# A change to a kernel

A Trainium2 kernel in raw Bass. Each change is traced through the code before it is run; then its result is given, and at the end why.

## The inputs

From the reference program:

~~~python
D_MODEL = 1024
BATCH = 1
SEQ = 1024
DEPTH = 2
DEC_BATCH = 8
DEC_SEQ = 1
PAST_LEN = 4096
PAGE_SIZE = 128
N_MIXERS = 2
N_CONV_LAYERS = (DEPTH + 1) // 2
N_ATTN_LAYERS = DEPTH // 2
CONV_WIDTH = 3
N_HEADS = 8
QK_NOPE_DIM = 128
QK_ROPE_DIM = 64
V_HEAD_DIM = 128
Q_LORA_RANK = 384
KV_LORA_RANK = 256
D_FF = 2816
ROPE_THETA = 10000.0
RMS_EPS = 1e-6
Q_BLOCK = 128
N_MOD = 6
ATTN_SCALE = (QK_NOPE_DIM + QK_ROPE_DIM) ** -0.5
kernel_name = 'hybrid_shortconv_mla_convffn_step'
~~~

The reference program's inputs, by name, type and shape:

~~~text
x_prompt: float32 [1, 1024, 1024]
x_sample: float32 [8, 1, 1024]
cache_kv_latent: float32 [1, 320, 128, 256]
cache_k_rope: float32 [1, 320, 128, 64]
state_mixconv: float32 [1, 8, 2, 1024]
state_ffnconv: float32 [2, 8, 2, 2816]
page_table: int32 [8, 32]
c_prompt: float32 [1, 1024]
c_sample: float32 [8, 1024]
mod_w: float32 [2, 1024, 6144]
mod_b: float32 [2, 6144]
norm_mix_pre: float32 [2, 1024]
norm_mix_post: float32 [2, 1024]
norm_ffn_pre: float32 [2, 1024]
norm_ffn_post: float32 [2, 1024]
sc_w_in: float32 [1, 1024, 3072]
sc_conv_w: float32 [1, 3, 1024]
sc_w_out: float32 [1, 1024, 1024]
mla_w_qa: float32 [1, 1024, 384]
mla_qa_norm: float32 [1, 384]
mla_w_qb: float32 [1, 384, 1536]
mla_w_kva: float32 [1, 1024, 320]
mla_kv_norm: float32 [1, 256]
mla_w_kvb: float32 [1, 256, 2048]
mla_w_o: float32 [1, 1024, 1024]
ffn_w_in: float32 [2, 1024, 5632]
ffn_conv_w: float32 [2, 3, 2816]
ffn_conv_b: float32 [2, 2816]
ffn_w_out: float32 [2, 2816, 1024]
~~~

## The kernel

This version passes the check below. Parts that the changes do not touch are left out, as marked.

~~~python
from contextlib import ExitStack, contextmanager
import numpy as np
import concourse.bass as bass
from concourse import mybir
F32 = mybir.dt.float32
F32R = mybir.dt.float32r
BF16 = mybir.dt.bfloat16
I32 = mybir.dt.int32
ALU = mybir.AluOpType
ACT = mybir.ActivationFunctionType
AX = mybir.AxisListType
P = 128
D = 1024
KD = D // P
TP = 1024
NS = 8
T = TP + NS
KT_TOK = TP // P
F = 2816
KF = F // P
UC, NU = T // 3, 3
PL = TP - (NU - 1) * UC
RB = UC // 4
H = 8
DN, DR, DV = 128, 64, 128
# ... lines 26 to 30 left out
EPS = 1e-6
SCALE = float(DN + DR) ** -0.5
NEG = -1e30
# ... lines 34 to 40 stand in the diff
    def __init__(self, slot, done, before, kt, loads):
        self.slot, self.done, self.before, self.kt, self.loads = slot, done, before, kt, loads
def block_plan():
    last, loads = [0] * 9, [0] * 9
    blocks, first = [], {}
    def add(stage, slots, kts, dmas=None):
        first[stage] = len(blocks)
        for n, (s, kt) in enumerate(zip(slots, kts)):
            loads[s] += 16 * (dmas[n] if dmas else 1)
            blocks.append(Block(s, len(blocks) + 1, last[s], kt, loads[s]))
            last[s] = len(blocks)
    resident = [5, 6, 7, 8, 0, 1, 2, 3]
    after = [4, 5] + [n % 5 for n in range(2 * KF - 2 + NU * KD * len(PARTS22))]
# ... lines 54 to 63 left out
class Tally:
    def __init__(self, n=0):
        self.n, self.loops = n, []
    def __call__(self, more=0):
        value = self.n + more
        for i, per in self.loops:
            value = i * per + value
        return value
    def add(self, k=1):
        self.n += k
def wait(eng, sem, value):
    if isinstance(value, int) and value <= 0:
        return
    eng.wait_ge(sem, value)
@contextmanager
def loop(eng, trips, per):
    entry = {t: t.n for t in per}
    with eng.Fori(0, trips) as i:
        for t, k in per.items():
            t.loops.append((i, k))
        yield i
    for t, k in per.items():
        assert t.n - entry[t] == k, (t.n - entry[t], k)
        t.n += (trips - 1) * k
        t.loops.pop()
def build(nc, ins, outs):
# ... lines 90 to 98 left out
        at = room[0]
# ... lines 100 to 102 left out
    def at(name, shape, off, dt=F32):
        assert name not in names
        names.add(name)
        return nc.alloc_sbuf_tensor_at(name, shape, dt, offset=off, align_bytes=8)
    T4, U4 = T * 4, UC * 4
    WB = KD * P * 4
    A_H = arena(2 * KD * T4)
    A_U = arena(38528)
    A_W = arena(4 * 2 * WB)
    A_A = arena(2 * KF * U4)
    A_C = arena(11136)
    A_S = arena(2752)
    assert room[0] <= nc.sbuf_usable_end, (room[0], nc.sbuf_usable_end)
    A_M, A_MW, A_MA = A_U, A_U + KD * T4, A_U + KD * T4 + 9 * WB
    xT = at("xT", [P, KD, T], A_U)
# ... lines 118 to 133 left out
    off = A_U + 2 * KD * U4 + 2 * WB
# ... lines 135 to 138 left out
    def small(name, shape, dt=F32):
        n = int(np.prod(shape[1:])) * (2 if dt == BF16 else 4)
        off = c0[0]
        c0[0] += (n + 31) // 32 * 32
        assert c0[0] <= A_S, name
        return at(name, shape, off, dt)
    modv = small("modv", [P, 2 * MODS * KD, MLANES])
    vec = small("vec", [P, 4, P])
    ident = small("ident", [P, P])
# ... lines 148 to 150 left out
    prev_mix = small("prev_mix", [P, KD, NS])
    prev_ffn = small("prev_ffn", [P, 2, KF, NS])
    sqx = [small("sqx0", [P, UC]), at("sqx1", [P, UC], A_S)]
    ss_x = at("ss_x", [P, UC], A_S + U4)
    tmp_s = small("tmp_s", [P, KD, NS])
    root_t = small("root_t", [P, 3, 4 * NU])
# ... lines 157 to 187 stand in the diff
    qn_hi = at("qn_hi", [P, KQ, T], A_M + KQ * T4, F32R)
    sqm = [at(f"sqm{i}", [P, T], A_M + (2 * KQ + i) * T4) for i in range(2)]
    kvbV = at("kvbV", [P, KC, H, DV], A_M + 2 * KQ * T4)
    kno = at("kno", [P, H, TP], A_M)
    v_sb = at("v_sb", [P, H, KT_TOK, DV], A_H)
    qno = at("qno", [P, H, T], A_H + KT_TOK * D * 4)
    assert KT_TOK * D * 4 + H * T4 <= 2 * KD * T4
    wn_hi = at("wn_hi", [P, KQ, H, DN], A_MW, F32R)
    off = slots_at[1]
# ... lines 197 to 203 left out
    off = A_MW
# ... lines 205 to 216 left out
    off = A_A + KQ * H * (DN + DR) * 4
    assert A_A - A_MA + KQ * H * (DN + DR) * 4 + 3 * T4 <= H * T4
    rsm = at("rsm", [P, T], off)
    off = A_MA
# ... lines 221 to 230 left out
    off = A_S
# ... lines 232 to 250 left out
    off = A_MW + KC * KTB + KTB // 2
# ... lines 252 to 255 left out
    off = kT_at[1] + KC * KTB + KTB // 2
# ... lines 257 to 263 left out
    off = (off + 31) // 32 * 32
# ... lines 265 to 267 left out
    with ExitStack() as ctx:
        ps = ctx.enter_context(nc.psum_tensor("ps", [P, 8, 512], F32))
        def bank(b):
            return ps[:, b, :]
        def upset(s):
            return ps[:, 3 * s:3 * s + NU, 0:UC]
        rs, stat_b = ps[:, 2, 0:UC], ps[0:RB, 2, UC:UC + 4]
        def chunked(ap):
            return ap.rearrange("p (c n) -> p c n", c=NU)
        def sem(name):
# ... lines 278 to 289 stand in the diff
        a_e, mul_done, conv_done, act_done = sem("a_e"), sem("mul_done"), sem("conv_done"), sem("act_done")
        g_ready, g_out = sem("g_ready"), [sem("g_out0"), sem("g_out1")]
# ... lines 292 to 295 left out
        so_added, sx_ready, sx_added = sem("so_added"), sem("sx_ready"), sem("sx_added")
        stat_ready, var_ready, root_ready = sem("stat_ready"), sem("var_ready"), sem("root_ready")
        inv_ready, rs_ready, invm_ready, rsm_ready = sem("inv_ready"), sem("rs_ready"), sem("invm_ready"), sem("rsm_ready")
        xc_in, t_done, x_new, x_out = sem("xc_in"), sem("t_done"), sem("x_new"), sem("x_out")
        u_ready, hh_ready, h_ready = sem("u_ready"), sem("hh_ready"), sem("h_ready")
# ... lines 301 to 341 left out
        def up_cols(c):
            return slice(c * UC, (c + 1) * UC)
        def ring(j):
            return bank(3 + j % 5)
        def kt_part(m, j):
# ... lines 347 to 352 stand in the diff
        AL0 = {"so": 0, "d0": 2, "op": 8, "d1": 11}
        def parts_of(d):
# ... lines 355 to 407 left out
        def _(sp):
            def load(n, src):
                k = blocks[n]
                wait(sp, w_done, k.before)
# ... lines 412 to 419 stand in the diff
            vrows(0, 123, kv_norm.rearrange("l (m p) -> (l m) p", p=P))
            for n, v in enumerate((n_mix_pre, n_mix_post, n_ffn_pre, n_ffn_post)):
                vrows(1, 16 * n, v.rearrange("l (m p) -> (l m) p", p=P))
            vrows(1, 64, ffn_conv_b.rearrange("l (m p) -> (l m) p", p=P))
            for l in range(2):
# ... lines 425 to 441 stand in the diff
                if d % 2 == 0:
                    for m in range(KD):
                        load(n + m, src[:, :, m * P:(m + 1) * P])
# ... lines 445 to 450 left out
            def load_ffn(l):
                n = first[f"f{l}"]
                for f in range(KF):
# ... lines 454 to 456 left out
            for f in range(KD):
# ... lines 458 to 466 stand in the diff
            for m in range(KC):
                load(n1 + m, block_cols(w_kva, m * P))
            src = w_kva.rearrange("(k p) m -> p k m", p=P)
            k = blocks[n1 + 2]
            wait(sp, w_done, k.before)
# ... lines 472 to 475 left out
            sp.wait_ge(h_ready, 3 * NU)
            sp.dma_start(wq_raw[:].rearrange("p k h n -> p k (h n)"), w_qb.rearrange("(k p) m -> p k m", p=P)
                         ).then_inc(wq_in, 16)
            for g in range(2):
                sp.dma_start(tabC[g * DR:(g + 1) * DR, :], rope_tab[0:DR, :]).then_inc(tab_in, 16)
                sp.dma_start(tabS[g * DR:g * DR + DR // 2, :], rope_tab[DR + DR // 2:P, :]).then_inc(tab_in, 16)
                sp.dma_start(tabS[g * DR + DR // 2:(g + 1) * DR, :], rope_tab[DR:DR + DR // 2, :]).then_inc(tab_in, 16)
# ... lines 483 to 485 left out
            sp.wait_ge(qn_r, NU)
# ... lines 487 to 508 left out
        def _(pool):
# ... lines 510 to 554 left out
            def down_moves(d):
# ... lines 556 to 566 left out
                pool.wait_ge(h_ready, NU * (d + 1) + 1)
# ... lines 568 to 572 left out
                store_x(d, 1)
# ... lines 574 to 580 stand in the diff
            load_act(0, 0)
            load_act(0, 1)
            store_tail(D, mix_p, mix_s[:, 1, :], 2)
# ... lines 584 to 637 left out
            for c in range(NU):
                for t0, n in y_tiles(c):
                    pool.wait_ge(yt_ea, yt + 1)
                    pool.wait_ge(yt_ed, yt + 1)
                    dst = y_sample if t0 == PL and c == NU - 1 else y_prompt[c * UC + t0:c * UC + t0 + n, :]
# ... lines 643 to 653 left out
            pool.wait_ge(state_out, 16 * 3)
# ... lines 655 to 657 left out
        def _(act):
            split = [0]
            def hi_to(n):
                while split[0] <= min(n, len(blocks) - 1):
                    k = blocks[split[0]]
                    act.wait_ge(raw_ready[k.slot], k.loads)
                    act.activation(w_hi[k.slot][:, 0:k.kt, :], w_raw[k.slot][:, 0:k.kt, :], ACT.Copy
                                   ).then_inc(hi_ready, 1)
                    split[0] += 1
# ... lines 667 to 692 stand in the diff
            def square_x(j, m, src, tiles):
                wait(act, x_new, KD * j + m + 1 - KD * NU if j >= NU else 0)
                wait(act, sx_added, 7 * j + max(1, m - 2) if m >= 2 else 7 * j - 1 + m)
                act.activation(tiles[m % 2][:], src[:, m, :], ACT.Square).then_inc(sx_ready, 1)
            def h_round(j, m, u, b):
                c = j % NU
                act.wait_ge(u_ready, KD * j + m + 1)
                if m == 0 and c == NU - 1:
                    act.activation(h_hi[:, :, TP:T], u[:, :, PL:UC], ACT.Copy)
                n = UC if c < NU - 1 else PL
                act.activation(h_hi[:, m, c * UC:c * UC + n], u[:, m, 0:n], ACT.Identity, bias=b[:, m, 0:1]
# ... lines 704 to 717 stand in the diff
                v, n = o_ready(d, c, m)
                act.wait_ge(v, n)
                i = KD * c + m
                if i == 0 and d != 2:
                    stage = ("sc", "f0", None, "f1")[d]
                    act.wait_ge(tail_out, 32 * (d + 1 if d < 2 else 3))
                    for u in range(2):
                        act.wait_ge(g_out[u], 8 * (UP0[stage] + (KF if d else KD)))
# ... lines 726 to 728 left out
                wait(act, so_added, k + max(1, m - 2) if m >= 2 else k - 1 + m)
# ... lines 730 to 732 left out
            def act_hi_group(d, i):
                c, k0, k1 = groups_of(d)[i]
                g = AL0[DOWN[d]] + i
                hi, _, raw = act_at(d, c, k0, k1)
# ... lines 737 to 740 left out
            def down8(d):
# ... lines 742 to 744 left out
                B = mod(l, 3)
# ... lines 746 to 790 left out
            def down22(d):
# ... lines 792 to 795 left out
                B = mod(1, 0)
# ... lines 797 to 842 left out
            def gate_hi(stage, f, dst):
                act.wait_ge(g_ready, UP0[stage] + f + 1)
                act.activation(dst[:, f, :], g_sb[f % 2][:, 0:UC], ACT.Copy).then_inc(gh_ready, 1)
            def conv_in(stage, f, n, parity):
                k = blocks[n]
                act.wait_ge(w_done, k.done)
                wait(act, conv_done, UP0[stage] + f)
                act.activation(chunked(a_sb[:, 2:2 + T]), upset(parity), ACT.Copy).then_inc(a_e, 1)
            hi_to(2)
            for f in range(KD):
                b = first["sc"] + 3 * f
                hi_to(b + 4)
                if f == 0:
# ... lines 856 to 863 stand in the diff
                act.preload_act_table(ACT.Silu)
                stage, n0 = f"f{l}", first[f"f{l}"]
                for f in range(KF):
                    b = n0 + 2 * f
                    hi_to(b + 3)
# ... lines 869 to 878 left out
            def square_root_m(n, k):
                act.wait_ge(varm_ready, n)
                act.activation(t_root[:, 0:k], t_var[:, 0:k], ACT.Sqrt).then_inc(rootm_ready, 1)
# ... lines 882 to 937 left out
            def vk_out(j, dst):
                act.wait_ge(vk_mm, j + 1)
                src = ring(j) if len(dst.shape) == 2 else ring(j).rearrange("p (h n) -> p h n", n=DV)
# ... lines 941 to 1022 left out
            act.activation(ovs[:], bank(0)[:, 0:H * NS].rearrange("p (h b) -> p h b", h=H), ACT.Copy).then_inc(ov_e, 1)
# ... lines 1024 to 1027 left out
        def _(dve):
            steps = Tally()
            split = [0]
            def step(ins):
                ins.then_inc(dve_step, 1)
                steps.add()
            def settle():
                dve.wait_ge(dve_step, steps())
            def lo_to(n):
                while split[0] <= min(n, len(blocks) - 1):
                    k = blocks[split[0]]
                    dve.wait_ge(hi_ready, k.done)
                    dve.tensor_tensor(w_lo[k.slot][:, 0:k.kt, :], w_raw[k.slot][:, 0:k.kt, :],
                                      w_hi[k.slot][:, 0:k.kt, :].bitcast(F32), ALU.subtract
                                      ).then_inc(w_ready, 1)
# ... lines 1043 to 1090 stand in the diff
                step(dve.tensor_tensor(w, dst, v, ALU.mult))
# ... lines 1092 to 1098 stand in the diff
                dve.wait_ge(root_ready, q)
                newton(4, inv_ready)
            def rs_in(q):
                dve.wait_ge(rs_ready, q)
            def add_squares(n, m, dst, tiles, sem_):
                wait(dve, sem_, n + m - 1)
                dve.tensor_tensor(dst[:], (tiles[0] if m == 1 else dst)[:], tiles[m % 2][:], ALU.add).then_inc(sem_, 1)
            def add_x(j, m, tiles):
                dve.wait_ge(sx_ready, KD * j + m + 1)
                add_squares(7 * j, m, ss_x, tiles, sx_added)
            def add_o(d, c, m):
# ... lines 1110 to 1128 stand in the diff
            def h_low(j, u, B, ms):
                c = j % NU
                n = UC if c < NU - 1 else PL
                for m in ms:
# ... lines 1133 to 1138 left out
                    if m == KD - 1:
                        ins.then_inc(h_ready, 1)
# ... lines 1141 to 1149 left out
            def scale_tiles(d, c, G, ms):
                n = UC if c < NU - 1 else PL
                t = 24 * d + KD * c
                for m in ms:
                    dve.scalar_tensor_tensor(o_sb[:, m, 0:n], o_sb[:, m, 0:n], G[:, m, 0:1], rs[:, 0:n],
                                             ALU.mult, ALU.mult).then_inc(t_done, 1)
                dve.wait_ge(xc_in, 16 * (NU * d + c + 1))
# ... lines 1157 to 1169 stand in the diff
            def act_lo_group(d, i):
                c, k0, k1 = groups_of(d)[i]
# ... lines 1172 to 1178 left out
            def down8(d, kt, t0):
                b, l, j0 = first[DOWN[d]], d // 2, NU * (d + 1)
                G, A, B = mod(l, 2), mod(l, 4), mod(l, 3)
# ... lines 1182 to 1236 left out
            def down22(d, t0):
# ... lines 1238 to 1240 left out
                G, A, B = mod(l, 5), mod(1, 1), mod(1, 0)
# ... lines 1242 to 1315 left out
            def gate(stage, f, n, parity):
                k = blocks[n]
                dve.wait_ge(w_done, k.done)
                wait(dve, g_out[f % 2], 8 * UP0[stage] + 16 * (f // 2))
                dve.tensor_tensor(chunked(g_sb[f % 2][:]), chunked(y_sb[:]), upset(parity), ALU.mult).then_inc(g_ready, 1)
# ... lines 1321 to 1324 left out
            def conv_start(h):
                dve.wait_ge(h_ready, h)
# ... lines 1327 to 1331 left out
            for f in range(KD):
                b = first["sc"] + 3 * f
                if f:
                    gate("sc", f - 1, b - 1, 1 - f % 2)
# ... lines 1336 to 1341 stand in the diff
                dve.tensor_tensor(chunked(a_sb[:, 2:2 + T]), chunked(a_sb[:, 2:2 + T]), upset(1 - f % 2), ALU.mult
                                  ).then_inc(mul_done, 1)
                lo_to(b + 5)
# ... lines 1345 to 1350 stand in the diff
            dve.sem_inc(tail_ready, 1)
            gate_low("sc", KD - 1, act8_hi, act8_lo)
            down8(0, KD, 0)
            def up(l):
                stage, n0 = f"f{l}", first[f"f{l}"]
                conv_start(NU * (2 * l + 2))
                for f in range(KF):
                    b = n0 + 2 * f
                    if f:
                        dve.wait_ge(act_done, l * KF + f)
# ... lines 1361 to 1367 left out
                dve.wait_ge(act_done, l * KF + KF)
                gate(stage, KF - 1, first[f"d{l}"] - 1, 1)
                dve.wait_ge(g_ready, UP0[stage] + KF)
# ... lines 1371 to 1542 left out
            dve.sem_inc(cmb_dve, 1)
# ... lines 1544 to 1549 left out
            dve.sem_inc(cmb_dve, 1)
# ... lines 1551 to 1557 left out
        def _(pe):
# ... lines 1559 to 1626 stand in the diff
                                    skip_group_check=True)
                return ins
            def spread(out, k0):
                for t in range(4):
# ... lines 1631 to 1636 stand in the diff
                token_sums(stat_b, ss_x).then_inc(stat_ready, 1)
            def stat_o(q, d, c):
                pe.wait_ge(so_added, 7 * (NU * d + c + 1))
                wait(pe, var_ready, q - 1)
                token_sums(stat_b, ss_o).then_inc(stat_ready, 1)
            def spread_x(q, d, c):
                pe.wait_ge(inv_ready, q)
                pe.wait_ge(t_done, 24 * d + KD * (c + 1))
                spread(rs, 0).then_inc(rs_ready, 1)
            def spread_o(q, d, c):
                pe.wait_ge(inv_ready, q)
                if d < 3 or c == 0:
                    pe.wait_ge(u_ready, KD * (NU * (d + 1) + c))
                else:
                    pe.wait_ge(t_done, 24 * d + KD * c)
# ... lines 1652 to 1662 stand in the diff
                    pe.matmul(o, w_hi[k.slot][:, t, :], h_hi[:, t, up_cols(c)], start=t == 0, stop=False)
                    pe.matmul(o, w_hi[k.slot][:, t, :], h_lo[:, t, up_cols(c)], start=False, stop=False)
                    ins = pe.matmul(o, w_lo[k.slot][:, t, :], h_hi[:, t, up_cols(c)], start=False, stop=t == KD - 1)
# ... lines 1666 to 1675 left out
            def out_tile(d, c, m, between):
# ... lines 1677 to 1681 left out
                for n, (k0, k1) in enumerate(parts):
# ... lines 1683 to 1691 left out
                    hi, lo, _ = act_at(d, c, k0, k1)
# ... lines 1693 to 1747 left out
            def ahead(d, a, v):
                h = NU * (d + 1)
                pe.wait_ge(h_ready, h + 2)
                wait(pe, o_e, 24 * d + 16 + 4)
# ... lines 1752 to 1757 left out
                pe.wait_ge(h_ready, h + 3)
# ... lines 1759 to 1761 left out
            for c in range(NU):
# ... lines 1763 to 1778 stand in the diff
                ahead(2 * l, b, b + 1)
                for f in range(1, KF):
# ... lines 1781 to 1790 left out
            def spread_m(n):
# ... lines 1792 to 1795 left out
                else:
                    pe.wait_ge(lat_r, 1)
                    wait(pe, qn_t, n - 3)
# ... lines 1799 to 1913 left out
            def scores(n):
# ... lines 1915 to 1922 left out
                for b in range(i // 4 + 1):
# ... lines 1924 to 1926 left out
                    if b == i // 4:
                        pe.matmul(out[:, k1 - P:k1], ident_b[:], mask_b[:], start=False, stop=False,
                                  skip_group_check=True)
# ... lines 1930 to 1977 left out
            def decode_scores(m):
# ... lines 1979 to 1984 left out
                for k in range(KC):
                    for g in range(4):
                        pe.matmul(rows(g), qlat[:, k, b, :], kT[z][k][:, g * 512:(g + 1) * 512], start=k == 0, stop=False,
                                  skip_group_check=True)
# ... lines 1989 to 2036 left out
            for k in range(KC):
                o = bank(3)[:, k * NS * H:(k + 1) * NS * H]
                pe.matmul(o, lat_row[:, k * P:(k + 1) * P], e_diag[:].rearrange("p b h -> p (b h)"), start=True, stop=False,
                          skip_group_check=True)
# ... lines 2041 to 2063 left out
def rope_table():
    half = DR // 2
# ... lines 2066 to 2070 left out
def kernel(**inputs):
# ... lines 2072 to 2074 left out
    arrays, ins, outs = {}, [], []
    for name in _INS:
# ... lines 2077 to 2082 left out
        ins.append(nc.dram_tensor(f"in_{name}", a.shape, mybir.dt.from_np(a.dtype), kind="ExternalInput").ap())
    arrays["in_rope"] = rope_table()
    ins.append(nc.dram_tensor("in_rope", (P, T), F32, kind="ExternalInput").ap())
    for name, shape in _OUTS:
        outs.append(nc.dram_tensor(f"out_{name}", shape, F32, kind="ExternalOutput").ap())
# ... lines 2088 to 2090 left out
~~~

## The check

Each version is built for the chip and then run in the instruction-level simulator with its race detector on. The run must end, and the outputs must be finite and agree with the reference within bounds. A version can fail by a data race, a semaphore race, a deadlock, NaN or inf, wrong values, a read of memory that it has not written, or a refusal by the build. The simulator fills memory that was never written with NaN and refuses most reads of bytes that still belong to an earlier tile. The race detector takes semaphore waits and drains, with what follows from them, as order. Queue order serves between TensorE's matmuls and transposes, except in the row-tile case below; on another engine it does not order a compute instruction's write after an earlier compute instruction's read, whatever the distance. It also counts as data races, when nothing orders them, two engines on one PSUM bank and 32-partition quadrant, reads included; two matmuls from different row tiles of one tiling mode into one bank and quadrant; and two Pool instructions in which different Q7 cores both read or both write the same 16 partitions, the cores being counted from each operand's start partition. A wait on an engine's compute instruction covers its earlier compute instructions. Most reads of SBUF or PSUM bytes last written under another tensor's name are refused, padding included.

## Change 1, to the kernel above

~~~diff
--- before.py
+++ after.py
@@ -34,7 +34,8 @@
 TAIL = 2 + NS
 MODS = 6
 MLANES = 1 + NS
-MB = 512
+MH = 3 * D
+MG = MH // 8
 PARTS8 = [(0, 8)]
 PARTS22 = [(0, 8), (8, 16), (16, 22)]
 class Block:
@@ -157,31 +158,35 @@
     t_var, t_root, t_inv = root_t[0:RB, 0, :], root_t[0:RB, 1, :], root_t[0:RB, 2, :]
     rows16 = small("rows16", [P, 2 * NS], I32)
     part8 = small("part8", [P, 1], I32)
+    csT = small("csT", [P, KD, MLANES])
     VA, VB = vec[:, 0, :], vec[:, 1, :]
     v_modb, v_scw, v_qan, v_kvn = VA[:, 0:96], VA[:, 96:120], VA[:, 120:123], VA[:, 123:125]
     v_norm = VB[:, 0:64]
     v_cb = VB[:, 64:108]
     x_in = at("x_in", [P, KT_TOK, D], A_H)
-    mod_raw = [at(f"mod_raw{b}", [P, KD, MB], A_H + KT_TOK * D * 4 + b * KD * MB * 4) for b in range(2)]
-    off = A_A
+    mod_raw = [at(f"mod_raw{b}", [P, MH], o + i * MH * 4)
+               for b, (o, i) in enumerate(((A_W, 0), (A_W, 1), (A_H + KT_TOK * D * 4, 0), (A_H + KT_TOK * D * 4, 1)))]
+    mod_late = [at(f"mod_late{b}", [P, MH], A_A + 2 * KD * U4 + b * MH * 4) for b in range(3)]
+    u8 = at("u8", [P, KD, UC], A_A)
+    sqs = [at(f"sqs{i}", [P, UC], A_A + KD * U4 + i * U4) for i in range(2)]
+    off = A_A + KD * U4 + 2 * U4
     xs_in = at("xs_in", [NS, D], off); off += D * 4
     c_in = at("c_in", [MLANES, D], off); off += D * 4
     packs = at("packs", [P, 4, P], off); off += 4 * P * 4
     mix_in = at("mix_in", [2 * NS, D], off); off += D * 4
     ffn_in = at("ffn_in", [2 * NS, 2, F], off); off += 2 * F * 4
     csil = at("csil", [MLANES, D], off); off += D * 4
-    csT = at("csT", [P, KD, MLANES], off); off += 512
     ptmp = at("ptmp", [P, KF, NS], off); off += 1024
-    mrow = [at(f"mrow{i}", [MLANES, MB], off + i * MB * 4) for i in range(2)]; off += 2 * MB * 4
+    mrow = [at("mrow0", [P, 2, MG], off)]; off += 2 * MG * 4
     assert off <= A_A + 2 * KF * U4
-    u8 = at("u8", [P, KD, UC], A_A)
-    sqs = [at(f"sqs{i}", [P, UC], A_A + KD * U4 + i * U4) for i in range(2)]
     off = A_U
     a_sb = at("a_sb", [P, 2 + T], off); off += (2 + T) * 4 + 24
     y_sb = at("y_sb", [P, T], off); off += T4
     g_sb = [at(f"g_sb{i}", [P, T], off + i * T4) for i in range(2)]; off += 2 * T4
     tail = at("tail", [P, KF, TAIL], off); off += KF * TAIL * 4 + 16
     tail_t = at("tail_t", [TAIL, F], A_U)
+    off = (off + 31) // 32 * 32
+    mrow.append(at("mrow1", [P, 2, MG], off)); off += 2 * MG * 4
     assert off <= slots_at[4] and F * 4 <= 3 * T4
     q_raw = at("q_raw", [P, KQ, T], A_M)
     qn_lo = at("qn_lo", [P, KQ, T], A_M, F32R)
@@ -278,12 +283,12 @@
             return ctx.enter_context(nc.semaphore(name))
         const_ready = sem("const_ready")
         vec_in, c_loaded, mix_loaded, ffn_loaded = sem("vec_in"), sem("c_loaded"), sem("mix_loaded"), sem("ffn_loaded")
-        x_loaded, xs_loaded, state_out = sem("x_loaded"), sem("xs_loaded"), sem("state_out")
+        x_loaded, xs_loaded, state_out = [sem("x_loaded0"), sem("x_loaded1")], sem("xs_loaded"), sem("state_out")
         csil_ready = sem("csil_ready")
         setup_t, setup_e = sem("setup_t"), sem("setup_e")
-        xt_t, xt_e = sem("xt_t"), sem("xt_e")
-        mod_loaded = [sem("mod_loaded0"), sem("mod_loaded1")]
-        mod_mm, mrow_e = sem("mod_mm"), sem("mrow_e")
+        xt_t, xt_ea, xt_ed = sem("xt_t"), sem("xt_ea"), sem("xt_ed")
+        mod_loaded = [sem(f"mod_loaded{b}") for b in range(4)]
+        mod_mm, mod_ea, mod_ed = sem("mod_mm"), sem("mod_ea"), sem("mod_ed")
         mod_t, mod_done = sem("mod_t"), sem("mod_done")
         raw_ready = [sem(f"raw_ready{i}") for i in range(9)]
         hi_ready, w_ready, w_done = sem("hi_ready"), sem("w_ready"), sem("w_done")
@@ -347,6 +352,21 @@
             if j < 8:
                 return kT[m % 2][j // 4][:, (j % 4) * 512:(j % 4 + 1) * 512]
             return kTr[m % 2][:, (j - 8) * 512:(j - 7) * 512]
+        def mod_tile(j):
+            if j < KD:
+                return mod_raw[j % 4], j % 4, 16 * (j // 4 + 1)
+            b = (j - KD) % 3
+            return mod_late[b], b, 32 + 16 * ((j - KD) // 3 + 1)
+        def mod_src(j):
+            h, k = j // KD, j % KD
+            return mod_w[h // 2][k * P:(k + 1) * P, h % 2 * MH:(h % 2 + 1) * MH]
+        MOD_STEPS = {p: (KD + 2 * i, KD + 2 * i + 1) for i, p in enumerate((1, 2, 3, 4, 6, 7, 8, 9, 11, 12, 13, 14))}
+        MOD_PART = {j: p for p, js in MOD_STEPS.items() for j in js}
+        MOD_TURN = {5: 1, 10: 2, 15: 3}
+        def modg(h, b):
+            return modv[:, h * 24 + 12 * b:h * 24 + 12 * (b + 1), :].rearrange("p (g i) c -> p i g c", g=4)
+        def modb(h, b):
+            return v_modb[:, h * 24 + 12 * b:h * 24 + 12 * (b + 1)].rearrange("p (g i) -> p i g", g=4)
         blocks, first = block_plan()
         UP0 = {"sc": 0, "f0": KD, "f1": KD + KF}
         DOWN = ["so", "d0", "op", "d1"]
@@ -412,8 +432,23 @@
                 sp.dma_start(w_raw[k.slot][:, 0:k.kt, :], src).then_inc(raw_ready[k.slot], 16)
             def vrows(t, r0, src):
                 sp.dma_start(packs[r0:r0 + src.shape[0], t, :], src).then_inc(vec_in, 16)
+            def load_mod(j):
+                dst, b, _ = mod_tile(j)
+                if KD <= j < KD + 3:
+                    sp.wait_ge(setup_e, 2)
+                if j >= KD + 3:
+                    sp.wait_ge(mod_mm, j - 2)
+                elif 4 <= j < KD:
+                    sp.wait_ge(mod_mm, j - 3)
+                sp.dma_start(dst[:], mod_src(j)).then_inc(mod_loaded[b], 16)
             sp.dma_start(c_in[0:1, :], c_prompt).then_inc(c_loaded, 16)
             sp.dma_start(c_in[1:MLANES, :], c_sample).then_inc(c_loaded, 16)
+            for z in range(2):
+                sp.dma_start(x_in[:, 4 * z:4 * z + 4, :], x_prompt[512 * z:512 * z + 512, :].rearrange("(t p) d -> p t d", p=P)
+                             ).then_inc(x_loaded[z], 16)
+            sp.dma_start(xs_in[:], x_sample).then_inc(xs_loaded, 16)
+            for j in range(4):
+                load_mod(j)
             vrows(0, 0, mod_b.rearrange("l (m p) -> (l m) p", p=P))
             vrows(0, 96, sc_conv_w.rearrange("k (m p) -> (k m) p", p=P))
             vrows(0, 120, qa_norm.rearrange("l (m p) -> (l m) p", p=P))
@@ -425,17 +460,9 @@
                 vrows(2 + l, 0, ffn_conv_w[l].rearrange("k (m p) -> (k m) p", p=P))
             sp.dma_start(mix_in[:], state_mix.rearrange("b k d -> (b k) d")).then_inc(mix_loaded, 16)
             sp.dma_start(ffn_in[:], state_ffn.rearrange("l b k d -> (b k) l d")).then_inc(ffn_loaded, 16)
-            sp.dma_start(x_in[:], x_prompt.rearrange("(t p) d -> p t d", p=P)).then_inc(x_loaded, 16)
-            sp.dma_start(xs_in[:], x_sample).then_inc(xs_loaded, 16)
-            mods = Tally(1)
-            for l in range(2):
-                with loop(sp, MODS, {mods: 2}) as i:
-                    for b in range(2):
-                        c = sp.snap(i * (2 * MB) + b * MB)
-                        sp.wait_ge(mod_mm, mods())
-                        mods.add()
-                        sp.dma_start(mod_raw[b][:], mod_w[l][:, bass.ds(c, MB)].rearrange("(k p) m -> p k m", p=P)
-                                     ).then_inc(mod_loaded[b], 16)
+            for j in range(4, KD):
+                load_mod(j)
+            sp.wait_ge(mod_mm, 6)
             def load_down(d, w):
                 src = w.rearrange("(k p) m -> p k m", p=P)
                 n = first[DOWN[d]]
@@ -458,9 +485,15 @@
                 for u, c in enumerate((D, 2 * D, 0)):
                     n = 3 * f + u
                     if n == 4:
+                        for j in range(KD, KD + 3):
+                            load_mod(j)
                         sp.wait_ge(h_ready, NU)
                         sp.wait_ge(x_saved, 16 * NU)
                     load(n, block_cols(sc_w_in, c + f * P))
+                    for j in range(KD + 3, 4 * KD):
+                        if MOD_PART[j - 3] + 5 == n:
+                            load_mod(j)
+            sp.wait_ge(mod_mm, 4 * KD)
             load_down(0, sc_w_out)
             load_ffn(0)
             n1 = first["m1"]
@@ -574,7 +607,8 @@
                 pool.wait_ge(h_ready, NU * (d + 1) + 2)
                 load_x(d, 2)
                 store_x(d, 2)
-            pool.wait_ge(xt_e, 2 * (KT_TOK + 1))
+            pool.wait_ge(xt_ea, KT_TOK + 1)
+            pool.wait_ge(xt_ed, KT_TOK + 1)
             for c in range(NU):
                 pool.dma_start(x_d[c], xT[:, :, up_cols(c)]).then_inc(x_saved, 16)
             store_g("sc", KD)
@@ -667,26 +701,14 @@
             act.preload_act_table(ACT.Silu)
             act.wait_ge(c_loaded, 32)
             act.activation(csil[:], c_in[:], ACT.Silu).then_inc(csil_ready, 1)
-            n = 0
             for t in range(KT_TOK + 1):
                 w = P if t < KT_TOK else NS
-                for half in range(2):
-                    act.wait_ge(xt_t, n + 1)
-                    act.activation(xT[:, 4 * half:4 * half + 4, t * P:t * P + w],
-                                   bank(5 + n % 3).rearrange("p (k t) -> p k t", k=4)[:, :, 0:w], ACT.Copy
-                                   ).then_inc(xt_e, 1)
-                    n += 1
-            mms, turned = Tally(2), Tally(-2)
-            def mod_evac():
-                for b in range(2):
-                    act.wait_ge(mod_mm, mms(1))
-                    wait(act, mod_t, turned(1))
-                    mms.add()
-                    turned.add()
-                    act.activation(mrow[b][:], bank(b)[0:MLANES, :], ACT.Copy).then_inc(mrow_e, 1)
-            mod_evac()
-            with loop(act, 2 * MODS - 1, {mms: 2, turned: 2}):
-                mod_evac()
+                act.wait_ge(xt_t, 2 * t + 1)
+                act.activation(xT[:, 0:4, t * P:t * P + w], bank(3 + 2 * t % 3).rearrange("p (k t) -> p k t", k=4)[:, :, 0:w],
+                               ACT.Copy).then_inc(xt_ea, 1)
+            def mod_evac(h):
+                act.wait_ge(mod_mm, KD * (h + 1))
+                act.activation(mrow[h > 0][:, 0, :], bank(6)[:, 0:MG], ACT.Copy).then_inc(mod_ea, 1)
             def root(q):
                 act.wait_ge(var_ready, q)
                 act.activation(t_root[:, 0:4], t_var[:, 0:4], ACT.Sqrt).then_inc(root_ready, 1)
@@ -704,14 +726,17 @@
                                ).then_inc(hh_ready, 1)
             def mod(l, kind):
                 return modv[:, (l * MODS + kind) * KD:(l * MODS + kind + 1) * KD, :]
-            act.wait_ge(xt_e, 2 * (KT_TOK + 1))
             act.preload_act_table(ACT.Sqrt)
+            act.wait_ge(xt_ea, KT_TOK + 1)
+            act.wait_ge(xt_ed, KT_TOK + 1)
             for c in range(NU):
                 for m in range(KD):
                     square_x(c, m, xT[:, :, up_cols(c)], sqs)
-                root(c + 1)
-                if c == 0:
-                    hi_to(1)
+            act.wait_ge(var_ready, NU)
+            act.activation(t_root, t_var, ACT.Sqrt).then_inc(root_ready, NU)
+            mod_evac(0)
+            hi_to(1)
+            for c in range(NU):
                 for m in range(KD):
                     h_round(c, m, u8, mod(0, 0))
             def out_tile(d, c, m):
@@ -856,8 +881,14 @@
                     act.wait_ge(x_saved, 16 * NU)
                 else:
                     gate_hi("sc", f - 1, act8_hi)
+                if f == 5:
+                    mod_evac(3)
                 conv_in("sc", f, b, f % 2)
+                if f == 3:
+                    mod_evac(2)
                 hi_to(b + 5)
+                if f == 1:
+                    mod_evac(1)
             gate_hi("sc", KD - 1, act8_hi)
             down8(0)
             def up(l):
@@ -1043,48 +1074,53 @@
                     split[0] += 1
             dve.wait_ge(rows_ready, 1)
             dve.tensor_scalar(part8[:], part8[:], 4, None, ALU.arith_shift_right).then_inc(rows_ready, 1)
+            step(dve.memset(ps[:, 6:8, :], 0.0))
+            settle()
+            dve.sem_inc(setup_e, 1)
             dve.wait_ge(setup_t, 1)
-            for t, r in enumerate((125, 108, 66, 66)):
-                step(dve.tensor_copy(vec[:, t, 0:r], bank(0)[:, t * P:t * P + r]))
-            dve.wait_ge(setup_t, 2)
             dve.tensor_copy(csT[:], bank(1)[:, 0:KD * MLANES].rearrange("p (k c) -> p k c", k=KD)).then_inc(setup_e, 1)
-            settle()
-            def taps(b, kt, w, dst):
-                state = bank(b)[:, 0:kt * 2 * NS].rearrange("p (m b k) -> p m b k", m=kt, b=NS)
+            for t in range(KT_TOK + 1):
+                w = P if t < KT_TOK else NS
+                dve.wait_ge(xt_t, 2 * t + 2)
+                dve.tensor_copy(xT[:, 4:8, t * P:t * P + w],
+                                bank(3 + (2 * t + 1) % 3).rearrange("p (k t) -> p k t", k=4)[:, :, 0:w]).then_inc(xt_ed, 1)
+            def taps(src, kt, w, dst):
+                state = src.rearrange("p (m b k) -> p m b k", m=kt, b=NS)
                 for k, out in ((0, dst), (1, ptmp[:, 0:kt, :])):
                     step(dve.tensor_tensor(out, state[:, :, :, k],
                                            w[:, k * kt:(k + 1) * kt].unsqueeze(2).to_broadcast([P, kt, NS]), ALU.mult))
                 settle()
                 step(dve.tensor_tensor(dst, dst, ptmp[:, 0:kt, :], ALU.add))
                 settle()
-            dve.wait_ge(setup_t, 3)
-            taps(2, KD, v_scw, prev_mix[:])
-            for l in range(2):
-                dve.wait_ge(setup_t, 4 + l)
-                taps(3 + l, KF, vec[:, 2 + l, :], prev_ffn[:, l])
-            dve.sem_inc(setup_e, 1)
-            mods = Tally()
-            with loop(dve, MODS, {mods: 4}) as i:
-                for b in range(4):
-                    mods.add()
-                    dve.wait_ge(mod_t, mods())
-                    m0 = i * 16 + 4 * b
-                    dve.tensor_tensor(modv[:, bass.ds(m0, 4), :],
-                                      bank(2 + b % 2)[:, 0:4 * MLANES].rearrange("p (m c) -> p m c", m=4),
-                                      v_modb[:, bass.ds(m0, 4)].unsqueeze(2).to_broadcast([P, 4, MLANES]),
-                                      ALU.add).then_inc(mod_done, 1)
-            dve.wait_ge(mod_done, 4 * MODS)
+            def vectors_in():
+                dve.wait_ge(setup_t, 2)
+                for t, r in enumerate((125, 108, 66, 66)):
+                    step(dve.tensor_copy(vec[:, t, 0:r], bank(0)[:, t * P:t * P + r]))
+                settle()
+                dve.wait_ge(setup_t, 5)
+                taps(bank(2)[:, 0:2 * NS * KD], KD, v_scw, prev_mix[:])
+                for l, src in enumerate((bank(2)[:, P:P + 2 * NS * KF], bank(1)[:, P:P + 2 * NS * KF])):
+                    taps(src, KF, vec[:, 2 + l, :], prev_ffn[:, l])
+                dve.sem_inc(setup_e, 1)
             def mod(l, kind):
                 return modv[:, (l * MODS + kind) * KD:(l * MODS + kind + 1) * KD, :]
             def gain(n, l):
                 return v_norm[:, (2 * n + l) * KD:(2 * n + l + 1) * KD].unsqueeze(2).to_broadcast([P, KD, MLANES])
-            for l in range(2):
-                for s in range(2):
-                    step(dve.scalar_tensor_tensor(mod(l, 3 * s + 1), mod(l, 3 * s + 1), 1.0, gain(2 * s, l),
-                                                  ALU.add, ALU.mult))
-                    step(dve.tensor_tensor(mod(l, 3 * s + 2), mod(l, 3 * s + 2), gain(2 * s + 1, l), ALU.mult))
-            settle()
-            def newton(k, sem_):
+            def mod_evac(h):
+                dve.wait_ge(mod_mm, KD * (h + 1))
+                dve.tensor_copy(mrow[h > 0][:, 1, :], bank(7)[:, 0:MG]).then_inc(mod_ed, 1)
+            def mod_finish(h):
+                l, s = h // 2, h % 2
+                dve.wait_ge(mod_t, h + 1)
+                for b in range(2):
+                    dve.tensor_tensor(modg(h, b), bank(6 + b)[:, 0:MG].rearrange("p (i g w) -> p i g w", g=4, w=32)[:, :, :, 0:MLANES],
+                                      modb(h, b).unsqueeze(3).to_broadcast([P, 3, 4, MLANES]), ALU.add).then_inc(mod_done, 1)
+                dve.wait_ge(mod_done, 2 * (h + 1))
+                step(dve.scalar_tensor_tensor(mod(l, 3 * s + 1), mod(l, 3 * s + 1), 1.0, gain(2 * s, l),
+                                              ALU.add, ALU.mult))
+                step(dve.tensor_tensor(mod(l, 3 * s + 2), mod(l, 3 * s + 2), gain(2 * s + 1, l), ALU.mult))
+                settle()
+            def newton(k, sem_, by=1):
                 dst, v, w = t_inv[:, 0:k], t_var[:, 0:k], t_root[:, 0:k]
                 step(dve.reciprocal(dst, w))
                 settle()
@@ -1092,7 +1128,7 @@
                 settle()
                 step(dve.scalar_tensor_tensor(w, w, -0.5, dst, ALU.mult, ALU.mult))
                 settle()
-                dve.scalar_tensor_tensor(dst, w, 1.5, dst, ALU.add, ALU.mult).then_inc(sem_, 1)
+                dve.scalar_tensor_tensor(dst, w, 1.5, dst, ALU.add, ALU.mult).then_inc(sem_, by)
             def inv_root(q):
                 dve.wait_ge(stat_ready, q)
                 dve.tensor_scalar(t_var[:, 0:4], stat_b, 1.0 / D, EPS, ALU.mult, ALU.add).then_inc(var_ready, 1)
@@ -1110,19 +1146,19 @@
                 if m:
                     dve.wait_ge(o_e, 24 * d + KD * c + m + 1)
                     add_squares(7 * (NU * d + c), m, ss_o, sq, so_added)
-            def modulate_s(j, x, u, A, B):
+            def modulate_s(j, x, u, A, B, rs):
                 step(dve.tensor_tensor(tmp_s[:], x[:, :, -NS:], A[:, :, 1:MLANES], ALU.mult))
                 settle()
                 step(dve.tensor_tensor(tmp_s[:], tmp_s[:], rs[:, PL:UC].unsqueeze(1).to_broadcast([P, KD, NS]), ALU.mult))
                 settle()
                 step(dve.tensor_tensor(u[:, :, PL:UC], tmp_s[:], B[:, :, 1:MLANES], ALU.add))
                 settle()
-            def modulate(j, x, u, A, B):
+            def modulate(j, x, u, A, B, rs=rs):
                 c = j % NU
                 n = UC
                 if c == NU - 1:
                     n = PL
-                    modulate_s(j, x, u, A, B)
+                    modulate_s(j, x, u, A, B, rs)
                 for m in range(KD):
                     dve.scalar_tensor_tensor(u[:, m, 0:n], x[:, m, 0:n], A[:, m, 0:1], rs[:, 0:n], ALU.mult, ALU.mult
                                              ).then_inc(u_ready, 1)
@@ -1157,13 +1193,20 @@
                 for m in ms:
                     dve.wait_ge(t_done, t + m + 1)
                     dve.tensor_tensor(xc[:, m, 0:n], xc[:, m, 0:n], o_sb[:, m, 0:n], ALU.add).then_inc(x_new, 1)
-            dve.wait_ge(xt_e, 2 * (KT_TOK + 1))
             for c in range(NU):
+                wait(dve, stat_ready, c)
                 for m in range(1, KD):
                     add_x(c, m, sqs)
-                inv_root(c + 1)
+            dve.wait_ge(stat_ready, NU)
+            dve.tensor_scalar(t_var, ps[0:RB, 2, UC:UC + 4 * NU], 1.0 / D, EPS, ALU.mult, ALU.add).then_inc(var_ready, NU)
+            dve.wait_ge(root_ready, NU)
+            newton(4 * NU, inv_ready, NU)
+            vectors_in()
+            mod_evac(0)
+            mod_finish(0)
+            for c in range(NU):
                 rs_in(c + 1)
-                modulate(c, xT[:, :, up_cols(c)], u8, mod(0, 1), mod(0, 0))
+                modulate(c, xT[:, :, up_cols(c)], u8, mod(0, 1), mod(0, 0), bank((2, 5, 2)[c])[:, 0:UC])
                 if c == 0:
                     lo_to(1)
                 h_low(c, u8, mod(0, 0), range(KD))
@@ -1336,6 +1379,12 @@
                 lo_to(b + 4)
                 if f:
                     gate_low("sc", f - 1, act8_hi, act8_lo)
+                if f == 2:
+                    mod_finish(1)
+                if f == 3:
+                    mod_evac(2)
+                if f == 5:
+                    mod_evac(3)
                 dve.wait_ge(a_e, f + 1)
                 k = blocks[b + 1]
                 dve.wait_ge(w_done, k.done)
@@ -1345,6 +1394,12 @@
                 dve.wait_ge(mul_done, f + 1)
                 conv("sc", f, v_scw, KD, prev_mix)
                 dve.wait_ge(conv_done, f + 1)
+                if f == 1:
+                    mod_evac(1)
+                if f == 3:
+                    mod_finish(2)
+                if f == 5:
+                    mod_finish(3)
             gate("sc", KD - 1, first["so"] - 1, (KD - 1) % 2)
             dve.wait_ge(g_ready, KD)
             settle()
@@ -1559,68 +1614,36 @@
             def trans(out, in_):
                 r = in_.shape[0]
                 return pe.transpose(out, in_, ident[0:r, 0:r])
-            pe.sem_inc(mod_mm, 2)
-            pe.wait_ge(const_ready, 5)
-            pe.wait_ge(vec_in, 16 * 11)
-            for t, r in enumerate((125, 108, 66, 66)):
-                ins = trans(bank(0)[:, t * P:t * P + r], packs[0:r, t, :])
-            ins.then_inc(setup_t, 1)
-            pe.wait_ge(csil_ready, 1)
-            for k in range(KD):
-                ins = trans(bank(1)[:, k * MLANES:(k + 1) * MLANES], csil[:, k * P:(k + 1) * P])
-            ins.then_inc(setup_t, 1)
-            pe.wait_ge(mix_loaded, 16)
-            for k in range(KD):
-                ins = trans(bank(2)[:, k * 2 * NS:(k + 1) * 2 * NS], mix_in[:, k * P:(k + 1) * P])
-            ins.then_inc(setup_t, 1)
-            pe.wait_ge(ffn_loaded, 16)
-            for l in range(2):
-                for k in range(KF):
-                    ins = trans(bank(3 + l)[:, k * 2 * NS:(k + 1) * 2 * NS], ffn_in[:, l, k * P:(k + 1) * P])
-                ins.then_inc(setup_t, 1)
-            pe.wait_ge(x_loaded, 16)
-            pe.wait_ge(xs_loaded, 16)
-            for n in range(2 * (KT_TOK + 1)):
-                t, half = n // 2, n % 2
-                wait(pe, xt_e, n - 2)
-                for k in range(4):
-                    c = (4 * half + k) * P
-                    src = x_in[:, t, c:c + P] if t < KT_TOK else xs_in[:, c:c + P]
-                    w = P if t < KT_TOK else NS
-                    ins = trans(bank(5 + n % 3)[:, k * P:k * P + w], src)
-                ins.then_inc(xt_t, 1)
-            pe.wait_ge(setup_e, 2)
-            mods, evacs, turns = [Tally(), Tally()], Tally(), Tally()
-            def mod_product(b):
-                mods[b].add(16)
-                pe.wait_ge(mod_loaded[b], mods[b]())
-                wait(pe, mrow_e, evacs(-1))
-                evacs.add()
-                for k in range(KD):
-                    ins = pe.matmul(bank(b)[0:MLANES, :], csT[:, k, :], mod_raw[b][:, k, :],
-                                    start=k == 0, stop=k == KD - 1)
+            def mod_product(j):
+                src, b, n = mod_tile(j)
+                h, k = j // KD, j % KD
+                pe.wait_ge(mod_loaded[b], n)
+                if k == 0:
+                    wait(pe, mod_done, 2 * h)
+                for g in range(8):
+                    ins = pe.matmul(bank(6 + g // 4)[32 * (g % 4):32 * (g % 4) + MLANES, 0:MG], csT[:, k, :],
+                                    src[:, g * MG:(g + 1) * MG], start=k == 0, stop=k == KD - 1, skip_group_check=True)
                 ins.then_inc(mod_mm, 1)
-            def mod_turn(b):
-                pe.wait_ge(mrow_e, turns(1))
-                wait(pe, mod_done, turns(-1))
-                turns.add()
-                for m in range(4):
-                    ins = pe.matmul(bank(2 + b)[:, m * MLANES:(m + 1) * MLANES], mrow[b][:, m * P:(m + 1) * P],
-                                    ident[0:MLANES, 0:MLANES], start=True, stop=True)
+            def mod_turn(h):
+                pe.wait_ge(mod_ea, h + 1)
+                pe.wait_ge(mod_ed, h + 1)
+                for b in range(2):
+                    for i in range(3):
+                        ins = trans(bank(6 + b)[:, i * P:(i + 1) * P], mrow[h > 0][:, b, i * P:(i + 1) * P])
                 ins.then_inc(mod_t, 1)
-            mod_product(0)
-            mod_product(1)
-            mod_turn(0)
-            mod_product(0)
-            mod_turn(1)
-            mod_product(1)
-            mod_turn(0)
-            with loop(pe, 2 * MODS - 2, {mods[0]: 16, mods[1]: 16, evacs: 2, turns: 2}):
-                mod_product(0)
-                mod_turn(1)
-                mod_product(1)
-                mod_turn(0)
-            mod_turn(1)
+            def mods_after(p):
+                for j in MOD_STEPS.get(p, ()):
+                    mod_product(j)
+                if p in MOD_TURN:
+                    mod_turn(MOD_TURN[p])
+            def first_stat(c):
+                pe.wait_ge(sx_added, 7 * (c + 1))
+                token_sums(ps[0:RB, 2, UC + 4 * c:UC + 4 * c + 4], ss_x).then_inc(stat_ready, 1)
+            def first_spread(c):
+                pe.wait_ge(inv_ready, NU)
+                if c == 2:
+                    pe.wait_ge(u_ready, KD)
+                spread(bank((2, 5, 2)[c])[:, 0:UC], 4 * c).then_inc(rs_ready, 1)
             def token_sums(out, src):
                 for t in range(src.shape[1] // RB):
                     ins = pe.matmul(out[:, t:t + 1], src[:, t * RB:(t + 1) * RB], ones[:, 0:1], start=True, stop=True,
@@ -1631,6 +1654,55 @@
                     ins = pe.matmul(out[:, t * RB:(t + 1) * RB], t_inv[:, k0 + t:k0 + t + 1].to_broadcast([RB, P]),
                                     ident[0:RB, 0:RB], start=True, stop=True, skip_group_check=True)
                 return ins
+            pe.wait_ge(const_ready, 5)
+            pe.wait_ge(csil_ready, 1)
+            for k in range(KD):
+                ins = trans(bank(1)[:, k * MLANES:(k + 1) * MLANES], csil[:, k * P:(k + 1) * P])
+            ins.then_inc(setup_t, 1)
+            for n in range(2 * (KT_TOK + 1)):
+                t, half = n // 2, n % 2
+                if n in (0, 8):
+                    pe.wait_ge(x_loaded[n // 8], 16)
+                if n == 2 * KT_TOK:
+                    pe.wait_ge(xs_loaded, 16)
+                if n >= 3:
+                    pe.wait_ge((xt_ea, xt_ed)[(n - 3) % 2], (n - 3) // 2 + 1)
+                for k in range(4):
+                    c = (4 * half + k) * P
+                    src = x_in[:, t, c:c + P] if t < KT_TOK else xs_in[:, c:c + P]
+                    w = P if t < KT_TOK else NS
+                    ins = trans(bank(3 + n % 3)[:, k * P:k * P + w], src)
+                ins.then_inc(xt_t, 1)
+            pe.wait_ge(setup_e, 2)
+            mod_product(0)
+            first_stat(0)
+            mod_product(1)
+            mod_product(2)
+            first_stat(1)
+            mod_product(3)
+            first_stat(2)
+            pe.wait_ge(vec_in, 16 * 11)
+            for t, r in enumerate((125, 108, 66, 66)):
+                ins = trans(bank(0)[:, t * P:t * P + r], packs[0:r, t, :])
+            ins.then_inc(setup_t, 1)
+            mod_product(4)
+            mod_product(5)
+            pe.wait_ge(var_ready, NU)
+            pe.wait_ge(mix_loaded, 16)
+            for k in range(KD):
+                ins = trans(bank(2)[:, k * 2 * NS:(k + 1) * 2 * NS], mix_in[:, k * P:(k + 1) * P])
+            ins.then_inc(setup_t, 1)
+            pe.wait_ge(ffn_loaded, 16)
+            for l in range(2):
+                for k in range(KF):
+                    ins = trans(bank(2 - l)[:, P + k * 2 * NS:P + (k + 1) * 2 * NS], ffn_in[:, l, k * P:(k + 1) * P])
+                ins.then_inc(setup_t, 1)
+            mod_product(6)
+            mod_product(7)
+            mod_turn(0)
+            pe.wait_ge(setup_e, 3)
+            for c in range(NU):
+                first_spread(c)
             def stat_x(q, j):
                 pe.wait_ge(sx_added, 7 * (j + 1))
                 wait(pe, var_ready, q - 1)
@@ -1652,11 +1724,6 @@
                 spread(rs, 0).then_inc(rs_ready, 1)
             def q_post(d, c):
                 return NU + 6 * d + (2 * c if d < 3 else c) + 1
-            for c in range(NU):
-                stat_x(c + 1, c)
-                pe.wait_ge(inv_ready, c + 1)
-                wait(pe, u_ready, KD * c)
-                spread(rs, 0).then_inc(rs_ready, 1)
             def product(n, o, c, between=None):
                 k = blocks[n]
                 for t in range(KD):
@@ -1763,16 +1830,21 @@
                 pe.wait_ge(h_ready, c + 1)
                 up_part(b, 0, [c])
                 up_part(b + 1, 1, [c])
+            mods_after(1)
             pe.wait_ge(a_e, 1)
             up_part(b + 2, 0, range(NU))
+            mods_after(2)
             for f in range(1, KD):
                 p, n = f % 2, b + 3 * f
                 pe.wait_ge(mul_done, f)
                 up_part(n, p, range(NU))
+                mods_after(3 * f)
                 pe.wait_ge(g_ready, f)
                 up_part(n + 1, 1 - p, range(NU))
+                mods_after(3 * f + 1)
                 pe.wait_ge(a_e, f + 1)
                 up_part(n + 2, p, range(NU))
+                mods_after(3 * f + 2)
             down(0, KD, 1, 0)
             def ffn(l):
                 b, u0 = first[f"f{l}"], UP0[f"f{l}"]
~~~

### Trace

1. The hunks in order.
   - Constants: MB becomes MH=3072 and MG=384.
   - Memory: csT becomes a small tensor. mod_raw becomes four tiles (two at A_W, two behind x_in). mod_late[0..2] is new in A_A. u8 and sqs now stand in front of xs_in, c_in, packs, mix_in, ffn_in, csil, ptmp and mrow0. mrow1 goes in A_U.
   - Semaphores: x_loaded is now a pair, xt_e splits into xt_ea/xt_ed, mod_loaded becomes four, mrow_e becomes mod_ea/mod_ed.
   - Helpers: mod_tile, MOD_STEPS, modg, modb.
   - SP: load_mod, an earlier x load, `sp.wait_ge(mod_mm, 6)`, late loads at n == 4 and later.
   - Pool: waits on xt_ea and xt_ed.
   - ACT: half of the xT copies, one Sqrt for all three chunks, mod_evac.
   - DVE: memset of banks 6 and 7, the other xT copies, vectors_in, mod_finish, a merged root, spreads in banks 2, 5, 2.
   - PE: new set-up order, products in column tiles, mods_after between up parts.

2. Sizes. UC = 344, so U4 = 1376. The staging area starts at A_A + 11008 + 2752 = 13760. xs_in ends at 17856, c_in 21952, packs 24000, mix_in 28096, ffn_in 50624, csil 54720, ptmp 55744, mrow0 58816. The bound is 2*22*1376 = 60544, so the assertion holds. mod_late starts at 22016 with 12288 bytes each: [0] is 22016..34304, [1] 34304..46592, [2] 46592..58880. It fits, but it covers nearly all staging: [0] lies on packs, mix_in and the head of ffn_in, [1] on ffn_in, [2] on ffn_in, csil, ptmp and mrow0.

3. Products on PE. Bank 6+g//4, rows 32*(g%4)..+9, columns 0:384 = 1536 bytes, inside a bank. Each g owns one quadrant, and the Trainium skill's PSUM page says the start flag clears only the bank and quadrants written, so eight open groups do not clear each other. Are rows 9..31 unwritten when mod_evac copies all partitions? `step(dve.memset(ps[:, 6:8, :], 0.0))` writes them, and `pe.wait_ge(setup_e, 2)` orders it first.

4. Reuse of banks 6 and 7. mod_turn(h) waits for both evacuations. The next k == 0 waits mod_done 2*h: h = 1 needs 2, given by mod_finish(0); h = 2 needs 4, given by mod_finish(1). Closed.

5. Progress of the parts. Products 8..15 run at p = 1..4, and turn 1 at p = 5. At f = 1, ACT issues a_e 2 before mod_evac(1). DVE reaches its mod_evac(1) after conv of f = 1, which needs the products of blocks 3 and 4, both before the turn. Turn 2 stands at p = 10 (f = 3), where both evacuations follow the same f. Turn 3 at p = 15 starts f = 5: it needs evac(3), issued on ACT before conv_in of f = 5 and on DVE after gate(4); gate(4) uses block 14, already done. mod_finish(3) follows in f = 5. No cycle shows.

6. mod_raw reuse. load_mod(4) waits mod_mm 1, and load_mod(7) waits 4: each waits for its tile's former product. Weight blocks land at A_W over mod_raw[0] and [1], whose last products are 4 and 5; `sp.wait_ge(mod_mm, 6)` closes that.

7. The root. Three first_stat calls write columns UC..UC+12 of bank 2; DVE reads after stat_ready 3. ss_x is rewritten only after `wait(dve, stat_ready, c)`. The mix transposes into bank 2 wait var_ready 3, after DVE's read. The first spreads wait setup_e 3, after the taps read bank 2. The third spread, again in bank 2, waits u_ready 8, the end of modulate(0). Closed.

8. Bank 5 for spread 1: its last reader was a DVE xT copy, ahead of inv_ready. Up parts for c = 2 write bank 5 after h_ready 3. Closed.

9. mrow1: from A_U the offsets are 4160 + 4128 + 8256 + 896 = 17440, within the former xT (33024 bytes). ACT and DVE write it at f = 1, after x_saved and a_e. It holds.

10. The late loads. Which wait protects staging before mod_late is written? `if KD <= j < KD + 3: sp.wait_ge(setup_e, 2)`. The increments of setup_e are: memset done, 1; csT copied, 2; end of vectors_in, 3. The old code had csT as 1 and the state taps as 2, so a count of 2 once meant that packs, csil, mix_in, ffn_in and ptmp were consumed. With the new memset increment it means only that csil has been transposed and copied.

11. Do other SP waits cover it? SP's order is wait mod_mm 6, then blocks 0..3, whose `before` values are zero if their slots are fresh, then load_mod(8), (9), (10), and only afterwards h_ready and x_saved. The strongest known event is product 5. On PE, product 5 is followed by `pe.wait_ge(mix_loaded, 16)`, the mix_in transposes, `pe.wait_ge(ffn_loaded, 16)` and the ffn_in transposes. These reads come after mod_mm 6 and nothing makes SP wait for setup_t 3 to 5. If slot waits did exist, the first block product needs h_ready and they could help.

12. Consequence for mod_late[0]: its DMA writes 22016..34304 while PE may still read mix_in (24000..28096) and ffn_in (28096 on). packs was read before product 4, so it is safe.

13. Consequence for mod_late[2]: it covers ptmp, written and read by DVE in vectors_in, and mrow0, written by ACT and DVE in mod_evac(0) and read by mod_turn(0). mod_evac(0) needs mod_mm 8, after everything SP has waited for. Even setup_e 3 would precede it.

14. Does timing alone make it a foreign-name read first? The four block loads and DMA latency make it uncertain whether mod_late[0] lands before the transposes. The missing order exists on every schedule, so a detector that follows waits reports it as a data race.

15. Weighing: products, banks and semaphore counts close; the single open place is the setup_e threshold in load_mod. The forecast is a data race between the SP DMAs into mod_late and the staging tiles mix_in, ffn_in, ptmp and mrow0, with a refused read under another name as the lesser possibility.

Verdict before the run: it fails with a data race (chance of passing: 5 in 100).

### Result

The version failed with a data race.

~~~text
RaceCondition: Single-core race (core 0)
WRITE(mod_late0_112) without proper synchronization with prior op READ(mix_in_121) which is PE instruction #145, but this WRITE is only synchronized with PE instructions through #144. The current op is SDMA packets on HWDGE queue of SP (qSPDynamicHW) engines 0,1,2,3,4,5,6,7,8,9,10,11,12,13,14,15 (#30 on engine 0).
Prior Instruction I-8207 :  PE Matmult wait:S[mix_loaded]>=16 out=[dt.float32@ps_set+1024:[[4096, 128], [1, 16]]] in=[dt.float32@ident_93_set:[[128, 16], [1, 16]], dt.float32@mix_in_121_set:[[1024, 16], [1, 128]]] start_tensor_calc=True stop_tensor_calc=True is_transpose=True tile_size=(32, 128) tile_position=(0, 0) 
Current Instruction I-267 :  SP DMACopy wait:S[setup_e]>=2 out=[dt.float32@mod_late0_112_set:[[3072, 128], [1, 3072]]] in=[dt.float32@in_mod_w_set+3072:[[6144, 128], [1, 3072]]] queue=qSPDynamicHW mode=Copy oob_is_err=True cce_op=AluOpType.bypass single_packet=False ant_dge_precooked=True  update:S[mod_loaded0]+=16
~~~

## Trying a fix

Steps 10 to 13 found this fault. The message pairs the DMA into `mod_late0`, held by `S[setup_e]>=2`, with PE's read of `mix_in` under `S[mix_loaded]>=16`. `mod_done` at 2 also covers `ffn_in`, `ptmp` and `mrow0`, which `setup_e` 3 does not.

~~~diff
--- before.py
+++ after.py
@@ -436,5 +436,5 @@
                 dst, b, _ = mod_tile(j)
                 if KD <= j < KD + 3:
-                    sp.wait_ge(setup_e, 2)
+                    sp.wait_ge(mod_done, 2)
                 if j >= KD + 3:
                     sp.wait_ge(mod_mm, j - 2)
~~~

DVE raises `mod_done` to 2 in `mod_finish(0)`, after `vectors_in` and after `mod_t` 1, so every staging read and both `mrow0` evacuations come first. Products 0 to 7 need none of the late loads, and SP next waits for `h_ready` 3, which already needs `mod_finish(0)`, so no deadlock is added. What remains is a second fault hidden behind this early race, in later reuse of the areas or in left-out lines. Chance of passing: 77 in 100.

The patched version failed with a data race.

~~~text
RaceCondition: Single-core race (core 0)
WRITE(u8_115) without proper synchronization with prior op READ(u8_115) which is DVE instruction #67, but this WRITE is only synchronized with DVE instructions through #64.
Prior Instruction I-4431 : DVE TensorScalarPtr wait:S[hh_ready]>=1 out=[dt.float32r@h_lo_51_set:[[8256, 128], [1, 344]]] in=[dt.float32@u8_115_set:[[2752, 128], [1, 344]], dt.float32@modv_91_set:[[864, 128], [1, 1]], dt.float32@h_hi_50_set:[[8256, 128], [1, 344]]] op0=AluOpType.add reverse0=False op1=AluOpType.subtract reverse1=False apply_transpose=False is_tensor_scalar_addr=False is_scalar_tensor_tensor=True is_tensor_tensor_scan=False negate_second_output=False 
[cut]
~~~

### A second try, on top of the first

The first fault is gone; one that it hid now shows. DVE #67, the `h_low` instruction of chunk 0 with `S[hh_ready]>=1`, reads `u8_115`, and a later write of `u8` is ordered only through #64. The message is cut before that write. Eight `modulate` writes, two blocks of `lo_to(1)` and then the first `h_low` put #64 at the last write of `modulate` for chunk 0, so the new write is likely chunk 1's first. The change set this off by taking the `add_x` loop and `inv_root(c + 1)` out of the chunk loop: the waits of `add_x` on `sx_added`, the `newton` steps and `settle()` stood between one chunk's `h_low` and the next `modulate`. Now only `rs_in(c + 1)` stands there, and it counts nothing after `h_low`. A repair is a wait on `h_ready`, raised by the last `h_low` instruction, for chunks 1 and 2.

~~~diff
--- before.py
+++ after.py
@@ -1207,4 +1207,5 @@
             for c in range(NU):
                 rs_in(c + 1)
+                wait(dve, h_ready, c)
                 modulate(c, xT[:, :, up_cols(c)], u8, mod(0, 1), mod(0, 0), bank((2, 5, 2)[c])[:, 0:UC])
                 if c == 0:
~~~

`h_ready` gains one per chunk, as PE's `pe.wait_ge(h_ready, c + 1)` shows, so count c covers all DVE reads of `u8` in the former chunk; the ACT reads are covered through `hh_ready`. The counted instruction stands earlier on DVE and needs nothing that the wait holds back, so no deadlock arises. The products between the up parts and `mrow1` seem ordered, but they had not been reached, so another hidden race remains possible. Chance of passing: 73 in 100.

The patched version passed the check.

The run confirms both waits, though the patched version was not run on a chip. They cure the two races. The first try's "which `setup_e` 3 does not" is false for `ffn_in` and `ptmp`, whose uses precede that count; it misses `mrow0` alone. The first three late loads are now issued only after the additions of `mod_finish(0)`. The second wait is wider than the single pair in the message: it holds the first write of a chunk until the last `h_low` instruction of the chunk before it.

## Why change 1 failed

The first race is decided by the rule of the check that one engine's write needs semaphore waits or drains, with what follows from them, to order it after another engine's earlier read. Before the change no modulation load touched staging: the weights went to `mod_raw` behind `x_in`, so no such wait was needed.

The second race rests on queue order, which outside TensorE does not order a compute instruction's write after an earlier compute instruction's read. That holds in the check even though both instructions stand on DVE. The DVE queue on a chip is strictly first in, first out, so for this pair the second wait may do no more there than meet the rule of the check.

`mod_done` 2 also closes a semaphore race that no run reported. Load 10 adds to `mod_loaded[2]`, on which product 6 waits for 32. SP knew only product 5, so those increments were ordered neither after that wait nor after the increments it counts. Now `mod_turn(0)`, and so product 6, comes first.

A chip could be harmed by the late loads: by the Trainium skill's DMA page the semaphore wait happens on the issuing sequencer, and nothing else holds the DMA back.

The trace in hindsight. The forecast was right. Steps 10 to 12 decided it, and step 13 shows why a threshold of 3 alone would have left `mrow0` open.

Step 15 is false in "the single open place is the setup_e threshold". The second run showed `u8` rewritten with no wait after `h_low(0)`, and `mod_loaded[2]` was open as well. Step 6 checked only the buffers, and step 7 only the root and the spreads.

Step 11's zero `before` values rest on left-out slot lines; the first message's bound of #144 settles that doubt.

To carry over. When a change adds an increment to a shared counting semaphore, recount what every old threshold now means. When new tiles overlay staging and reuse a load semaphore, check both the last reader of the bytes and the last waiter on the semaphore. When a step is hoisted out of a loop, ask which later iteration relied on its waits.
